# A change to a kernel

A Trainium2 kernel in Tile. Each change is traced through the code before it is run; then its result is given, and at the end why.

## The inputs

From the reference program:

~~~python
D_MODEL = 1024
BATCH = 1
SEQ = 512
DEPTH = 1
CHUNK = 64
EPS = 1e-6
D_MIX = D_MODEL
D_A = D_MIX // 2
A_HEADS = 4
A_HEAD_DIM = D_A // A_HEADS
GMLP_BLOCK = 128
D_B = D_MIX - D_A
B_HEADS = 4
B_KEY_DIM = D_B // B_HEADS
B_VAL_DIM = D_B // B_HEADS
D_BK = B_HEADS * B_KEY_DIM
D_BV = B_HEADS * B_VAL_DIM
D_IN = 2 * D_A + 2 * D_BK + 2 * D_BV
N_GROUPS = 4
EXPERTS_PER_GROUP = 8
N_EXPERTS = N_GROUPS * EXPERTS_PER_GROUP
TOP_K_IN_GROUP = 2
D_EXPERT = D_MODEL // 2
MOE_BLOCK = 256
DEPTH_2 = 2
N_MIXERS = 4
CONV_WIDTH = 3
CONV_DIM = D_MODEL
DIL_WINDOWS = (128, 512, 2048)
DIL_RATES = (1, 4, 16)
DIL_HEADS = 8
DIL_HEAD_DIM = D_MODEL // DIL_HEADS
DIL_DIM = DIL_HEADS * DIL_HEAD_DIM
SWA_HALF = 128
SWA_Q_HEADS = 16
SWA_KV_HEADS = 4
SWA_HEAD_DIM = 64
SWA_DIM = SWA_Q_HEADS * SWA_HEAD_DIM
DIFF_HEADS = 8
DIFF_HEAD_DIM = D_MODEL // (2 * DIFF_HEADS)
DIFF_DIM = DIFF_HEADS * 2 * DIFF_HEAD_DIM
Q_BLOCK = 128
ROPE_THETA = 10000.0
NORM_EPS = 1e-6
SUBLN_EPS = 1e-5
def setup_inputs(seed=0):
    out = dict(first_inputs(seed))
    for name, value in second_inputs(seed + 1).items():
        if name != "x":
            out[name + "_2"] = value
    return out
def setup_inputs(seed=0):
    import zlib
    import numpy as np
    out = dict(_drawn_inputs(seed))
    spreads = {}
    factors = {'gmlp_v_gain': 2.936,
     'hgrn_lower_bounds': 4.022,
     'b_group_router': 6.424,
     'b_expert_router': 3.454,
     'norm_g_2': 5.666,
     'final_g_2': 2.822}
    for name, (base, spread) in spreads.items():
        noise = np.random.default_rng([zlib.crc32(name.encode()), seed]).standard_normal(out[name].shape)
        drawn = base * np.exp(spread * noise) if base else spread * noise
        out[name] = __import__('jax').numpy.asarray(drawn.astype(out[name].dtype))
    for name, factor in factors.items():
        out[name] = (out[name] * factor).astype(out[name].dtype)
    return out
~~~

## The kernel

This version passes the check below. Parts that the changes do not touch are left out, as marked.

~~~python
from collections import deque
from itertools import count
from functools import partial
from contextlib import ExitStack
import concourse.bass as bass
import concourse.tile as tile
from concourse import mybir
from concourse._compat import with_exitstack
F32 = mybir.dt.float32
F32R = mybir.dt.float32r
BF = mybir.dt.bfloat16
I32 = mybir.dt.int32
AF = mybir.ActivationFunctionType
OP = mybir.AluOpType
AX = mybir.AxisListType
PSUM = bass.MemoryType.PSUM
S, D = 512, 1024
KT = D // 128
NT = S // 128
NE, NG, EPG = 32, 4, 8
CAP = 64
NEXTRA = 8
FIXED = 4
BIGS, MIDS = 2, 14
SIZES = (2, 2, 4, 1, 2, 2, 2, 4, 1, 2, 2, 2, 4, 2)
NU = len(SIZES)
MORE = 7
def units():
    places = {1: list(range(FIXED, FIXED + BIGS)), 4: list(range(FIXED + BIGS + MIDS, NE)),
              2: list(range(FIXED)) + list(range(FIXED + BIGS, FIXED + BIGS + MIDS))}
    of = [tuple(places[n].pop(0) for _ in range(n)) for n in SIZES]
    return of, {i: 128 * u + 128 // len(x) * e for u, x in enumerate(of) for e, i in enumerate(x)}
UNITS, FIRST = units()
HEADS = 8
EPS = 1e-6
BIG = 1.0e6
NEG = -1.0e30
SLOTS = 23
SCRATCH = 2048
# ... lines 40 to 48 left out
):
    nc = tc.nc
    V, A, P, T = nc.vector, nc.scalar, nc.gpsimd, nc.tensor
    dbg = dbg or {}
    cp = ctx.enter_context(tc.tile_pool(name="const", bufs=1))
    wp = ctx.enter_context(tc.tile_pool(name="big", bufs=SLOTS))
    sp = ctx.enter_context(tc.tile_pool(name="small", bufs=2))
    pp = ctx.enter_context(tc.tile_pool(name="psum", bufs=8, space=PSUM))
# ... lines 57 to 59 left out
    def W(shape, dt=F32, name="w"):
        if name in fixed:
            return fixed[name]
        live[0] += 1
        return wp.tile(shape, dt, tag="w", name=name)
    def free(*ts):
        if not fixed:
            live[0] -= len(ts)
    def bank(shape=(128, 512), name="ps"):
        return pp.tile(list(shape), F32, tag="b", name=name)
    def mm(o, l, r, start, stop):
        T.matmul(o, l, r, start=start, stop=stop)
# ... lines 72 to 75 left out
    def want(src, shape, cut=True):
        specs.append((src, shape, cut))
        return len(specs) - 1
    def emit_load():
        j = at["load"]
        src, shape, _ = specs[j]
        if callable(src):
            src = src()
        loaded[j] = W(shape, name="ld")
        wlive[0] += 0 if specs[j][2] else 1
        nc.sync.dma_start(loaded[j] if specs[j][2] else loaded[j].rearrange("p k f -> p (k f)"), src)
        at["load"] = j + 1
    def emit_split(cuts=1):
# ... lines 89 to 91 left out
        _, shape, cut = specs[j]
# ... lines 93 to 106 left out
    def pump():
        while (at["load"] < min(len(specs), at["limit"]) and at["load"] - at["split"] < at["depth"]
               and live[0] < SLOTS - at["reserve"] and wlive[0] < at["most"]):
            emit_load()
    def presplit():
        j = at["split"]
        if j < at["load"] and j < at["taken"] + at["ahead"] and live[0] < SLOTS - 1 and specs[j][2]:
            for _ in emit_split():
                pass
    def get(j):
        while at["split"] <= j:
            for _ in emit_split():
                pass
        at["taken"] = j + 1
        return parts.pop(j) if specs[j][2] else loaded.pop(j)
    side, back = deque(), deque()
    def step(queue):
        while queue:
            try:
                next(queue[0])
                return
            except StopIteration:
                queue.popleft()
    def drain(queue=side):
        while queue:
            step(queue)
    def feat_spec(src, c0):
        return want(src[:, c0:c0 + 256].rearrange("(k p) f -> p k f", p=128), [128, 8, 256])
    def tok_spec(src, c0, order=(0, 1)):
        return [want(src[a * 512:(a + 1) * 512, c0:c0 + 512].rearrange("(k p) f -> p k f", p=128),
                     [128, 4, 512]) for a in order]
    xr = x[0].rearrange("(t p) d -> p t d", p=128)
    h = cp.tile([128, NT, D], F32, name="h")
# ... lines 140 to 157 left out
    ident = cp.tile([128, 128], F32, name="ident")
    ones = cp.tile([128, NE], F32, name="ones")
    def differences(t):
        P.iota(t, pattern=[[1, 128]], base=0, channel_multiplier=-1, allow_small_or_imprecise_dtypes=True)
        return t
    jp = differences(sp.tile([128, 512], F32, name="jp", tag="sq")[:, :128])
    V.tensor_scalar(ident, jp, 0.0, None, op0=OP.is_equal)
    mhalf = cp.tile([128, 8], F32, name="mhalf")
    V.memset(mhalf, -0.5)
    def rstd(out, ss, n, eps, w):
        P.tensor_scalar(out, ss, 1.0 / n, eps, op0=OP.mult, op1=OP.add)
        P.tensor_tensor(out, out, mhalf[:, :w], op=OP.pow)
    class Split:
        def __init__(self):
            self.t = {}
        def quad(self, a):
            if a not in self.t:
                self.t[a] = [W([128, 4, 512], F32R, name=n) for n in ("ah", "al")]
            return self.t[a]
        def __getitem__(self, k):
            hi, lo = self.quad(k // 4)
            return hi[:, k % 4, :], lo[:, k % 4, :]
        def free(self):
            for t in self.t.values():
                free(*t)
    def sumsq(t, src, out, junk):
        if t % 4 == 2:
            V.scalar_tensor_tensor(junk[:, 1, :], src, 1.0, src, op0=OP.mult, op1=OP.mult, accum_out=out)
        else:
            A.activation(junk[:, 0, :], src, AF.Square, accum_out=out)
    def turn_split(dst, half, t, src, order=False):
        turn_low(*turn_high(dst, half, t, src, order))
    def turn_low(lo, p3, hi):
        V.tensor_tensor(lo, p3, hi.bitcast(F32), op=OP.subtract)
    def turn_high(dst, half, t, src, order=False):
        pt = bank()
        for k in range(4):
            T.transpose(pt[:, k * 128:(k + 1) * 128], src[:, k * 128:(k + 1) * 128], ident)
        return high_of(dst, half, t, pt, order)
    def high_of(dst, half, t, pt, order=False):
        hi, lo = dst.quad(half)
        if order:
            p3 = pt.rearrange("p (k i c) -> p k c i", k=4, c=4)
            hi, lo = (a.rearrange("p k (c i) -> p k c i", c=4)[:, :, :, 32 * t:32 * t + 32] for a in (hi, lo))
        else:
            p3 = pt.rearrange("p (k s) -> p k s", k=4)
            hi, lo = (a[:, :, t * 128:(t + 1) * 128] for a in (hi, lo))
        A.activation(hi, p3, AF.Copy)
        return lo, p3, hi
    LB, NB2, BS, NGC, BM, CK, CC, FG = 0, 8, 16, 20, 36, 84, 108, 116
    NROW = 124
    rows = sp.tile([128, 512], F32, name="rows", tag="sg")[:NROW, :128]
    cols = cp.tile([128, NROW], F32, name="cols")
    ph = ExitStack()
    hp_ = ph.enter_context(tc.tile_pool(name="phase1", bufs=1))
    smask = hp_.tile([128, 512], F32, name="smask")
    cm_f = hp_.tile([128, 128], F32, name="cm_f")
    cmask = hp_.tile([128, 128], I32, name="cmask")
    sv = hp_.tile([128, 4, 2, 4], F32, name="sv")
    so = hp_.tile([128, 4, 4, 2], F32, name="so")
    dec = hp_.tile([128, 4, 8], F32, name="dec")
    dlast = hp_.tile([128, 4, 8], F32, name="dlast")
    lbt = hp_.tile([128, 6, 4], F32, name="lbt")
    lb, oml = lbt[:, 0, :], lbt[:, 1, :]
    RUN = 6
    def run_group(ps, terms, first=True, last=True):
        terms = list(terms)
        for n, (l, r) in enumerate(terms):
            mm(ps, l, r, first and n == 0, last and n == len(terms) - 1)
            if n % RUN == RUN - 1:
                yield
    def passes(pairs):
        for lh, ll, rh, rl in pairs:
            yield lh, rh
            yield lh, rl
            yield ll, rh
    def feat_job(j, act, evac, m0):
        hi, lo = get(j)
        for m in range(2):
            ps = bank()
            c = slice(m * 128, (m + 1) * 128)
            yield from run_group(ps, passes(
                (hi[:, k, c], lo[:, k, c], *act[k]) for k in range(KT)))
            evac(m0 + m, ps)
        free(hi, lo)
    def half_pass(ps, w, act, t, a, first, last):
        c = slice(t * 128, (t + 1) * 128)
        return run_group(ps, passes(
            (act[4 * a + k][0][:, c], act[4 * a + k][1][:, c], w[0][:, k, :], w[1][:, k, :])
            for k in range(4)), first, last)
    def tok_job(js, act, evac, order=(0, 1)):
        ps = {}
        for n, a in enumerate(order):
            w = get(js[n])
            for t in range(NT):
                if n == 0:
                    ps[t] = bank()
                yield from half_pass(ps[t], w, act, t, a, n == 0, n == 1)
                if n == 1:
                    evac(t, ps[t])
            free(*w)
    def half_job(j, act, evac, a):
        w = get(j)
        for t in range(NT):
            ps = bank()
            yield from half_pass(ps, w, act, t, a, True, True)
            evac(t, ps)
        free(*w)
    def tile_job(js, act, evac, order=(0, 1)):
        wts = [get(j) for j in js]
        for t in range(NT):
            ps = bank()
            for n, a in enumerate(order):
                yield from half_pass(ps, wts[n], act, t, a, n == 0, n == 1)
            evac(t, ps)
        free(*[b for w in wts for b in w])
    def drive(gen, every=2, back_every=2):
        n = 0
        for _ in gen:
            n += 1
            pump()
            presplit()
            if n % every == 0:
                step(side)
            if n % back_every == 0:
                step(back)
    mods = {}
    def mod_task(l, eng):
        acc = W([128, 2, D], name="acc")
        m = cp.tile([128, 24], F32, name=f"mod{l}")
        wms = deque()
        todo = [(part, n) for part in range(3) for n in range(4)]
        def load(part, n):
            wm = W([128, 2, D], name="wm")
            eng.dma_start(wm, w_mod_2[l, n * 256:(n + 1) * 256, part * D:(part + 1) * D]
                          .rearrange("(k p) f -> p k f", p=128))
            wms.append(wm)
        load(*todo[0])
        for i, (part, n) in enumerate(todo):
            if i + 1 < len(todo):
                load(*todo[i + 1])
            yield
            wm = wms.popleft()
            dst = acc[:, part % 2, :]
            for k in range(2):
                s = cs[:, 2 * n + k:2 * n + k + 1]
                if n + k == 0:
                    V.tensor_scalar(dst, wm[:, k, :], s, None, op0=OP.mult)
                else:
                    V.scalar_tensor_tensor(dst, wm[:, k, :], s, dst, op0=OP.mult, op1=OP.add)
                yield
            free(wm)
            if n == 3:
                for _ in range(3):
                    yield
                pc = bank()
                for j in range(8):
                    mm(pc[:, j:j + 1], dst[:, j * 128:(j + 1) * 128], ones[:, 0:1], True, True)
                b = BM + 24 * l + 8 * part
                V.tensor_tensor(m[:, 8 * part:8 * part + 8], pc[:, :8], cols[:, b:b + 8], op=OP.add)
                yield
        V.scalar_tensor_tensor(m[:, 8:16], m[:, 8:16], 1.0, cols[:, NGC + 8 * l:NGC + 8 * l + 8],
                               op0=OP.add, op1=OP.mult)
        mods[l] = (m[:, 0:8], m[:, 8:16], m[:, 16:24])
        free(acc)
        yield
    def bc_row(vec, dst):
        for a in range(2):
            pt = bank()
            for k in range(4):
                T.transpose(pt[:, k * 128:(k + 1) * 128], vec[:, 4 * a + k:4 * a + k + 1].to_broadcast([128, 128]), ident)
            A.activation(dst[:, a * 512:(a + 1) * 512], pt, AF.Copy)
    def load_row(src):
        t = W([128, 2, D], name="row")
        nc.scalar.dma_start(t[:, 0, :], src.to_broadcast([128, D]))
        return t
    cs = cp.tile([128, 8], F32, name="cs")
    xs = [W([128, 2, D], name="xs") for _ in range(2)]
    junk = W([128, 2, D], name="junk")
    ss1 = cp.tile([128, 8], F32, name="ss1")
    nT = Split()
    def norm1(t):
        x_t = xs[t // 2][:, t % 2, :]
        sumsq(t, h[:, t, :], ss1[:, t:t + 1], junk)
        rstd(ss1[:, 4 + t:5 + t], ss1[:, t:t + 1], D, EPS, 1)
        V.scalar_tensor_tensor(x_t, h[:, t, :], ss1[:, 4 + t:5 + t], g1[:, 0, :], op0=OP.mult, op1=OP.mult)
    def turn1(t):
        for half in range(2):
            turn_split(nT, half, t, xs[t // 2][:, t % 2, half * 512:(half + 1) * 512])
    for pos, n, ap in (
            [(LB, 8, hgrn_lower_bounds.rearrange("l (r c) -> (l r) c", c=128)),
             (NB2, 8, norm2_gain[0].rearrange("(r c) -> r c", c=128)),
             (BS, 4, gmlp_b_s[0]),
             (NGC, 16, norm_g_2.rearrange("l (r c) -> (l r) c", c=128))]
            + [(BM + 24 * l, 24, b_mod_2[l].rearrange("(r c) -> r c", c=128)) for l in range(2)]
            + [(CK, 24, conv_k_2[0].rearrange("j (r c) -> (j r) c", c=128)),
               (CC, 8, c_2[0].rearrange("(r c) -> r c", c=128)),
               (FG, 8, final_gain.rearrange("(r c) -> r c", c=128))]):
        nc.sync.dma_start(rows[pos:pos + n, :], ap)
    rowg = W([128, 4, 512], name="rowg")
    ws = rowg[:, 2, :].rearrange("p (g j) -> p g j", g=4)
    wsT = rowg[:, 3, :].rearrange("p (g j) -> p g j", g=4)
    nc.sync.dma_start(rowg[:, 0, :], gmlp_v_gain[0:1, :].to_broadcast([128, 512]))
    nc.sync.dma_start(rowg[:, 1, :], hgrn_out_gain[0:1, :].to_broadcast([128, 512]))
    nc.sync.dma_start(ws, gmlp_w_s[0].rearrange("g i j -> i g j"))
    pump()
    norm1(0)
    turn1(0)
    norm1(1)
    for _ in emit_split(2):
        pass
    turn1(1)
    at["ahead"] = 0
    def start():
        for t in range(2, NT):
            norm1(t)
        yield
        for t in range(2, NT):
            turn1(t)
            yield
            yield
            at["ahead"] = t - 1
        V.memset(ones, 1.0)
        pc = bank()
        T.transpose(pc[:, :NROW], rows, ident[:NROW, :NROW])
        V.tensor_copy(cols, pc[:, :NROW])
        V.memset(smask, 1.0)
        V.memset(smask.rearrange("p (c s) -> p c s", s=64)[:, :, 0:1], 0.0)
        V.tensor_scalar(cm_f, jp, 0.0, None, op0=OP.is_ge)
        V.memset(cm_f[0:64, 64:128], 0.0)
        V.tensor_copy(cmask, cm_f)
        pw = bank()
        for g in range(4):
            T.transpose(pw[:, g * 128:(g + 1) * 128], ws[:, g, :], ident)
        V.tensor_copy(rowg[:, 3, :], pw)
        V.memset(wsT[64:128, :, 0:64], 0.0)
        r0, r1 = cols[:, LB:LB + 4], cols[:, LB + 4:LB + 8]
        V.tensor_tensor(lbt[:, 0, :], r0, r1, op=OP.max)
        V.tensor_tensor(lbt[:, 1, :], r0, lbt[:, 0, :], op=OP.subtract)
        V.tensor_tensor(lbt[:, 2, :], r1, lbt[:, 0, :], op=OP.subtract)
        A.activation(lbt[:, 3:5, :], lbt[:, 1:3, :], AF.Exp)
        V.tensor_tensor(lbt[:, 4, :], lbt[:, 3, :], lbt[:, 4, :], op=OP.add)
        V.reciprocal(lbt[:, 5, :], lbt[:, 4, :])
        V.tensor_tensor(lbt[:, 0, :], lbt[:, 3, :], lbt[:, 5, :], op=OP.mult)
        V.tensor_scalar(lbt[:, 1, :], lbt[:, 0, :], -1.0, 1.0, op0=OP.mult, op1=OP.add)
        A.activation(cs, cols[:, CC:CC + 8], AF.Sigmoid)
        V.tensor_tensor(cs, cs, cols[:, CC:CC + 8], op=OP.mult)
        back.append(mod_task(0, P))
    side.append(start())
    IV = W([128, 4, 512], name="iv")
    def ev_i(t, ps):
        A.activation(IV[:, t, :], ps, AF.Copy)
    drive(tok_job(j_i, nT, ev_i), every=1)
    drain()
    free(*xs, junk, g1)
    HA, HB = {}, {}
    HO = W([128, 4, 512], name="ho")
    def ev_f(m, ps):
        F, K = HA[m // 2][:, m % 2, :], HA[m // 2][:, 2 + m % 2, :]
        A.activation(F, ps, AF.Sigmoid)
        V.tensor_scalar(F, F, oml[:, m:m + 1], lb[:, m:m + 1], op0=OP.mult, op1=OP.add)
        V.tensor_scalar(K, F, -1.0, 1.0, op0=OP.mult, op1=OP.add)
    def ev_q(m, ps):
        Q = HB[m // 2][:, m % 2, :]
        A.activation(Q, ps, AF.Sigmoid)
        V.tensor_tensor(Q, ps, Q, op=OP.mult)
    def ch(ap):
        return ap.rearrange("p (c s) -> p c s", s=64)
    hgrn_done = []
    def hgrn(a):
        ha, hb = HA[a], HB[a]
        hc = W([128, 4, 512], name="hc")
        F, K, Q, B, BMt, E2 = ([t[:, i + l, :] for l in range(2)]
                               for t, i in ((ha, 0), (ha, 2), (hb, 0), (hb, 2), (hc, 0), (hc, 2)))
        E1 = F
        A.activation(ha[:, 0:2, :], ha[:, 0:2, :], AF.Ln)
        for l in range(2):
            V.tensor_tensor_scan(B[l], smask, F[l], 0.0, op0=OP.mult, op1=OP.add)
            V.tensor_tensor(ch(BMt[l]), ch(B[l]), ch(B[l])[:, :, 31:32].to_broadcast([128, 8, 64]), op=OP.subtract)
        yield
        A.activation(ha[:, 0:2, :], hc[:, 0:2, :], AF.Exp)
        A.activation(hc[:, 2:4, :], hc[:, 0:2, :], AF.Exp, scale=-1.0)
        for l in range(2):
            A.activation(dec[:, 2 * a + l, :], ch(B[l])[:, :, 63], AF.Exp)
            A.activation(dlast[:, 2 * a + l, :], ch(BMt[l])[:, :, 63], AF.Exp)
        A.activation(hb[:, 2:4, :], hb[:, 2:4, :], AF.Exp)
        hd = W([128, 4, 512], name="hd")
        P.memset(hd[:, 0:2, :], 0.0)
        yield
        V.tensor_tensor(hc[:, 2:4, :], hc[:, 2:4, :], ha[:, 2:4, :], op=OP.mult)
        V.tensor_tensor(ha[:, 0:2, :], ha[:, 0:2, :], hb[:, 0:2, :], op=OP.mult)
        for l in range(2):
            V.tensor_tensor(ch(BMt[l]), ch(E2[l]), dlast[:, 2 * a + l, :, None].to_broadcast([128, 8, 64]), op=OP.mult)
        P.tensor_tensor(hb[:, 2:4, :], hb[:, 2:4, :], hb[:, 0:2, :], op=OP.mult)
        for _ in range(8):
            yield
        SC, KDT = ([hd[:, i + l, :] for l in range(2)] for i in (0, 2))
        ST = W([128, 2, 8, 128], name="st")
        for l in range(2):
            ps = bank()
            for n in range(4):
                c = slice(n * 128, (n + 1) * 128)
                mm(ps[:, c], E2[l][:, c], E1[l][:, c], True, True)
            pk = bank()
            for n in range(4):
                c = slice(n * 128, (n + 1) * 128)
                T.transpose(pk[:, c], BMt[l][:, c], ident)
            for n in range(4):
                c = slice(n * 128, (n + 1) * 128)
                V.copy_predicated(SC[l][:, c], cmask, ps[:, c])
            A.activation(KDT[l], pk, AF.Copy)
            yield
        free(ha, hc)
        yield
        for l in range(2):
            m = 2 * a + l
            e = slice(m * 128, (m + 1) * 128)
            us = [bank(), bank()]
            for n in range(7):
                r = slice((n % 2) * 64, (n % 2) * 64 + 64)
                mm(us[n % 2][:, (n // 2) * 128:(n // 2 + 1) * 128], KDT[l][r, (n // 2) * 128:(n // 2 + 1) * 128],
                   IV[r, n // 2, e], True, True)
            st = ST[:, l]
            for n in range(7):
                u = us[n % 2][:, (n // 2) * 128:(n // 2 + 1) * 128]
                if n == 0:
                    V.tensor_copy(st[:, 1, :], u)
                else:
                    V.scalar_tensor_tensor(st[:, n + 1, :], st[:, n, :], dec[:, m, n:n + 1], u,
                                           op0=OP.mult, op1=OP.add)
            yield
        for _ in range(2 + a):
            yield
        po_ = []
        for l in range(2):
            m = 2 * a + l
            e = slice(m * 128, (m + 1) * 128)
            st = ST[:, l]
            po = bank()
            for n4 in range(4):
                c = slice(n4 * 128, (n4 + 1) * 128)
                if n4:
                    mm(po[:, c], SC[l][:, c], IV[:, n4, e], True, False)
                else:
                    for b in range(2):
                        mm(po[64 * b:64 * b + 64, c], SC[l][:, b * 64:(b + 1) * 64], IV[:, n4, e], True, b == 0)
                for n in range(max(2 * n4, 1), 2 * n4 + 2):
                    b = n % 2
                    mm(po[64 * b:64 * b + 64, c], B[l][:, n * 64:(n + 1) * 64], st[:, n, :], False, True)
            po3 = po.rearrange("p (t e) -> p t e", e=128)
            sq = sp.tile([128, 512], F32, name="sq", tag="sq")
            A.activation(sq, po, AF.Square)
            V.tensor_reduce(so[:, m, :, 0], sq.rearrange("p (t e) -> p t e", e=128), axis=AX.X, op=OP.add)
            rstd(so[:, m, :, 1], so[:, m, :, 0], 128, EPS, 4)
            po_.append(po3)
            yield
        for l in range(2):
            m = 2 * a + l
            e = slice(m * 128, (m + 1) * 128)
            V.tensor_tensor(HO[:, :, e], po_[l], so[:, m, :, 1:2].to_broadcast([128, 4, 128]), op=OP.mult)
        e = slice(a * 256, (a + 1) * 256)
        P.tensor_tensor(HO[:, :, e], HO[:, :, e], rowg[:, 1:2, e].to_broadcast([128, 4, 256]), op=OP.mult)
        free(hb, hd, ST)
        hgrn_done.append(a)
    for a in range(2):
        HA[a] = W([128, 4, 512], name="ha")
        drive(feat_job(j_f[a], nT, ev_f, 2 * a), every=1)
        HB[a] = W([128, 4, 512], name="hb")
        drive(feat_job(j_q[a], nT, ev_q, 2 * a), every=1)
        side.append(hgrn(a))
    GV = W([128, 4, 512], name="gv")
    def ev_v(t, ps):
        gv = GV[:, t, :]
        A.activation(gv, ps, AF.Gelu)
        sq = sp.tile([128, 512], F32, name="sq", tag="sq")
        A.activation(sq, gv, AF.Square)
        V.tensor_reduce(sv[:, t, 0, :], sq.rearrange("p (g e) -> p g e", e=128), axis=AX.X, op=OP.add)
        rstd(sv[:, t, 1, :], sv[:, t, 0, :], 128, EPS, 4)
        if t:
            scale_v(t - 1)
    def scale_v(t):
        g3 = GV[:, t, :].rearrange("p (g e) -> p g e", e=128)
        V.tensor_tensor(g3, g3, sv[:, t, 1, :, None].to_broadcast([128, 4, 128]), op=OP.mult)
        P.tensor_tensor(GV[:, t, :], GV[:, t, :], rowg[:, 0, :], op=OP.mult)
    drive(tok_job(j_v, nT, ev_v), every=1)
    MX = W([128, 4, 512], name="mx")
    def gmlp_mix():
        scale_v(NT - 1)
        yield
        for n in range(4):
            pm = bank()
            for g in range(4):
                c = slice(g * 128, (g + 1) * 128)
                mm(pm[:, c], wsT[:, g, :], GV[:, n, c], True, True)
            V.tensor_tensor(MX[:, n, :].rearrange("p (g e) -> p g e", e=128),
                            pm.rearrange("p (g e) -> p g e", e=128),
                            cols[:, BS:BS + 4, None].to_broadcast([128, 4, 128]), op=OP.add)
            yield
        free(GV)
    side.append(gmlp_mix())
    cT = Split()
    def ev_g(t, ps):
        while len(hgrn_done) < 2:
            step(side)
        sg = sp.tile([128, 512], F32, name="sg", tag="sg")
        A.activation(sg, ps, AF.Sigmoid)
        V.tensor_tensor(sg, sg, ps, op=OP.mult)
        V.tensor_tensor(HO[:, t, :], HO[:, t, :], sg, op=OP.mult)
        side.append(cat_b(t))
    def cat_b(t):
        yield
        turn_split(cT, 1, t, HO[:, t, :])
        if t == NT - 1:
            free(HO)
    drive(tok_job(j_g, nT, ev_g), every=1)
    free(IV)
    def add_o(c):
        def add(t, ps):
            V.tensor_tensor(h[:, t, c * 512:(c + 1) * 512], h[:, t, c * 512:(c + 1) * 512], ps, op=OP.add)
        return add
    for c in range(2):
        drive(half_job(j_o[1, c], cT, add_o(c), 1), every=1)
    free(*cT.t.pop(1))
    def cat_a(t):
        yield
        turn_split(cT, 0, t, MX[:, t, :])
        yield
    def ev_u(t, ps):
        gu = sp.tile([128, 512], F32, name="gu", tag="sg")
        A.activation(gu, ps, AF.Gelu)
        V.tensor_tensor(MX[:, t, :], MX[:, t, :], gu, op=OP.mult)
        side.append(cat_a(t))
    drive(tok_job(j_u, nT, ev_u), every=1)
    nT.free()
    free(rowg)
    jw = {}
    ids = {}
    def id_of(i):
        if i not in ids:
            ids[i] = (nc.sync if i < NE else P).value_load(xi[0:1, i:i + 1], min_val=0, max_val=NE - 1)
        return ids[i]
    def weights_of(n, i, a):
        src = (w_gate, w_up, w_down)[n]
        src = src[0, i:i + 1] if i < FIXED else src[0, bass.ds(id_of(i), 1)]
        src = src.rearrange("o (q j) f -> q (o j f)", q=128)
        return src[:, a * 2048:(a + 1) * 2048]
    for unit_ in UNITS:
        for n in range(3):
            for a in range(2):
                for i in unit_:
                    jw[n, i, a] = want(partial(weights_of, n, i, a), [128, 4, 512], False)
    def moe_get(j):
        at["split"] = at["taken"] = j + 1
        while at["load"] <= j:
            emit_load()
        return loaded.pop(j)
    ph.close()
    ph = ExitStack()
    rp = ph.enter_context(tc.tile_pool(name="phase2", bufs=1))
    def small(shape, name, dt=F32):
        return rp.tile(shape, dt, name=name)
    wr = small([128, KT, NG + NE], "wr", F32)
    rbias = small([128, NG + NE], "rbias", F32)
    dec = small([128, NE], "dec", F32)
    P.iota(dec, pattern=[[-1, NE]], base=100, channel_multiplier=0, allow_small_or_imprecise_dtypes=True)
    io256 = small([128, 256], "io256", F32)
    P.iota(io256.rearrange("p (e s) -> p e s", e=FIXED), pattern=[[S, FIXED], [1, CAP]], base=0, channel_multiplier=0,
           allow_small_or_imprecise_dtypes=True)
    pcol = small([128, NU + NEXTRA], "pcol", F32)
    P.iota(pcol, pattern=[[128, NU + NEXTRA]], base=0, channel_multiplier=1, allow_small_or_imprecise_dtypes=True)
    ones_b = small([128, 128], "ones_b", BF)
    V.memset(ones_b, 1.0)
    tri_b = small([128, 128], "tri_b", BF)
    V.tensor_scalar(tri_b, differences(sp.tile([128, 512], F32, name="jp", tag="sq")[:, :128]), 0.0, None, op0=OP.is_gt)
    P.dma_start(wr[:, :, 0:NG], w_group_router[0].rearrange("(k p) g -> p k g", p=128))
    P.dma_start(wr[:, :, NG:], w_expert_router[0].rearrange("(k p) g -> p k g", p=128))
    P.dma_start(rbias[:, 0:NG], b_group_router[0:1, :].to_broadcast([128, NG]))
    P.dma_start(rbias[:, NG:], b_expert_router[0:1, :].to_broadcast([128, NE]))
    n2c = cols[:, NB2:NB2 + 8]
    n2p = small([128, KT], "n2p")
    P.dma_start(n2p, norm2_gain[0].rearrange("(q j) -> q j", j=KT))
    V.tensor_tensor(wr, wr, n2c[:, :, None].to_broadcast([128, KT, NG + NE]), op=OP.mult)
    hH = [W([128, 2, D], F32R, name="hH") for _ in range(2)]
    hL = [W([128, 2, D], F32R, name="hL") for _ in range(2)]
    ss2 = small([128, 3, NT], "ss2")
    lg = small([128, NT, NG + NE], "lg")
    def bc(ap, shape):
        return ap.to_broadcast(shape)
    gl = lg[:, :, 0:NG]
    el = lg[:, :, NG:]
    q1 = small([128, 8, NT], "q1")
    gm, gs, gi, w1, w2, tq = (q1[:, n, :] for n in range(6))
    ii, mx = small([128, 2, NT], "ii"), small([128, 2, NT], "mx")
    ga, gb = small([128, NG], "ga"), small([128, NT, NG], "gb")
    ea, eb = small([128, NE], "ea"), small([128, 2, NE], "eb")
    on1 = small([128, 2, NT, NE], "on1", BF)
    mb = small([128, NT, NE], "mb", BF)
    rk = small([128, 2, NT], "rk")
    sl, ov = small([128, 2, NT], "sl"), small([128, 2, NT], "ov")
    LG = {}
    def logits(t):
        if t not in LG:
            LG[t] = bank()
        return LG[t][:, :NG + NE]
    def select(t):
        def first_max(src, w, m, place, have=False):
            tmp = eb[:, 0, :w]
            if not have:
                V.tensor_reduce(m, src, axis=AX.X, op=OP.max)
            V.scalar_tensor_tensor(tmp, src, m, dec[:, :w], op0=OP.is_equal, op1=OP.mult)
            V.tensor_reduce(place, tmp, axis=AX.X, op=OP.max)
        c = slice(t, t + 1)
        V.scalar_tensor_tensor(lg[:, t, :], logits(t), ss2[:, 2, c], rbias, op0=OP.mult, op1=OP.add)
        first_max(gl[:, t, :], NG, gm[:, c], gi[:, c])
        V.tensor_scalar(ga, dec[:, :NG], gi[:, c], NEG, op0=OP.not_equal, op1=OP.mult)
        V.tensor_tensor_reduce(ea.rearrange("p (g e) -> p g e", e=EPG), el[:, t, :].rearrange("p (g e) -> p g e", e=EPG),
                               bc(ga[:, :, None], [128, NG, EPG]), 1.0, 3 * NEG, OP.add, OP.max, mx[:, 0, c])
        yield
        first_max(ea, NE, mx[:, 0, c], ii[:, 0, c], True)
        V.tensor_scalar(on1[:, 0, t, :], dec, ii[:, 0, c], None, op0=OP.is_equal)
        V.scalar_tensor_tensor(ea, on1[:, 0, t, :], 2 * NEG, ea, op0=OP.mult, op1=OP.add)
        yield
        first_max(ea, NE, mx[:, 1, c], ii[:, 1, c])
        V.scalar_tensor_tensor(mb[:, t, :], dec, ii[:, 1, c], on1[:, 0, t, :], op0=OP.is_equal, op1=OP.add)
        V.tensor_scalar(on1[:, 1, t, :], dec, ii[:, 1, c], None, op0=OP.is_equal)
        V.tensor_scalar(sl[:, :, t], ii[:, :, t], -float(S), 100.0 * S, op0=OP.mult, op1=OP.add)
    def rank(t):
        pr = bank()
        for u in range(t + 1):
            mm(pr[:, :NE], ones_b if u < t else tri_b, mb[:, u, :], u == 0, u == t)
        for n in range(2):
            V.scalar_tensor_tensor(eb[:, 1, :], on1[:, n, t, :], 1.0, pr[:, :NE], op0=OP.mult, op1=OP.mult,
                                   accum_out=rk[:, n, t:t + 1])
        V.tensor_tensor(sl[:, :, t], sl[:, :, t], rk[:, :, t], op=OP.add)
    def one_hots(t, og, s, eng):
        a, b = og[:, 1, t, :], og[:, 0, t, :]
        io = io256[:, 0:og.shape[3]]
        if eng is V:
            V.tensor_scalar(a, io, s[:, 0, t:t + 1], None, op0=OP.is_equal)
            V.scalar_tensor_tensor(b, io, s[:, 1, t:t + 1], a.bitcast(F32), op0=OP.is_equal, op1=OP.add)
        else:
            eng.tensor_scalar(a, io, s[:, 0, t:t + 1], None, op0=OP.is_equal)
            eng.tensor_scalar(b, io, s[:, 1, t:t + 1], None, op0=OP.is_equal)
            eng.tensor_tensor(b, a.bitcast(F32), b.bitcast(F32), op=OP.add)
    def weights():
        V.tensor_tensor(gb, gl, bc(gm[:, :, None], [128, NT, NG]), op=OP.subtract)
        A.activation(gb, gb, AF.Exp)
        V.tensor_tensor(tq, mx[:, 1, :], mx[:, 0, :], op=OP.subtract)
        A.activation(w2, tq, AF.Exp)
        V.tensor_reduce(gs, gb, axis=AX.X, op=OP.add)
        V.tensor_scalar(w1, w2, 1.0, None, op0=OP.add)
        V.tensor_tensor(w1, w1, gs, op=OP.mult)
        V.reciprocal(w1, w1)
        V.tensor_tensor(w2, w2, w1, op=OP.mult)
    def route_turn(t, a):
        c = slice(a * 512, (a + 1) * 512)
        sq = sp.tile([128, 512], F32, name="sq", tag="sq")
        A.activation(sq, h[:, t, c], AF.Square, accum_out=ss2[:, a, t:t + 1])
        pt = bank()
        for k in range(4):
            T.transpose(pt[:, k * 128:(k + 1) * 128], h[:, t, (4 * a + k) * 128:(4 * a + k + 1) * 128], ident)
        nr = sp.tile([128, 4, 128], F32, name="nr", tag="sg")
        A.activation(nr, pt.rearrange("p (k s) -> p k s", k=4), AF.Copy)
        if a:
            r = ss2[:, 2, t:t + 1]
            P.tensor_tensor(r, ss2[:, 0, t:t + 1], ss2[:, 1, t:t + 1], op=OP.add)
            rstd(r, r, D, EPS, 1)
        return nr
    def route(t, a, nr):
        for k in range(4):
            mm(logits(t), nr[:, k, :], wr[:, 4 * a + k, :], a + k == 0, a * k == 3)
        if a:
            r = ss2[:, 2, t:t + 1]
            H, L = hH[t // 2][:, t % 2, :], hL[t // 2][:, t % 2, :]
            H4, L4 = (a_.rearrange("p (j q) -> p q j", j=KT) for a_ in (H, L))
            h4 = h[:, t, :].rearrange("p (q j) -> p q j", j=KT)
            A.activation(H4, h4, AF.Copy, scale=r)
            work = select(t)
            for n in range(3):
                later(n, next, work, None)
            def low():
                V.scalar_tensor_tensor(L4, h4, r, H4.bitcast(F32), op0=OP.mult, op1=OP.subtract)
            later(2, low)
    at["depth"], at["reserve"], at["most"] = 30, 0, 12
    OG = {0: W([128, 2, NT, 256], F32R, name="og")}
    due, clock, order = [], [0], count()
    def later(n, fn, *args):
        due.append((clock[0] + n, next(order), fn, args))
    def tick(n=1):
        clock[0] += n
        while due and min(due)[0] <= clock[0]:
            d = min(due)
            due.remove(d)
            d[2](*d[3])
    def turn_then_route(t, a):
        later(1, route, t, a, route_turn(t, a))
        if a:
            later(5, rank, t)
            if t < NT - 1:
                later(5, one_hots, t, OG[0], sl, P)
    def last_job():
        wts = [get(j_o[0, c]) for c in range(2)]
        for t in range(NT):
            for c in range(2):
                ps = bank()
                for n, _ in enumerate(half_pass(ps, wts[c], cT, t, 0, True, True)):
                    yield
                    if n:
                        add_o(c)(t, ps)
                    tick()
                later(1, turn_then_route, t, c)
        free(*[b for w in wts for b in w])
# ... lines 770 to 780 left out
    PX = [bank() for _ in range(KT // 2)]
    def first_gather(ts, ks):
        for k in ks:
            for t in ts:
                for n, src in enumerate((hH, hL)):
                    mm(PX[k // 2][:, 256 * (k % 2):256 * (k % 2) + 256], src[t // 2][:, t % 2, k * 128:(k + 1) * 128],
                       OG[0][:, 0, t, :], k % 2 + t + n == 0, k % 2 + t + n == NT + 1)
# ... lines 788 to 794 left out
    RW = None
    def rows_of(n, src):
        pt = bank()
        for t in range(NT):
            T.transpose(pt[:, t * 128:(t + 1) * 128], bc(src[:, t:t + 1], [128, 128]), ident)
        if n % 2:
            A.activation(RW[:, n, :], pt, AF.Copy)
        else:
            V.tensor_copy(RW[:, n, :], pt)
    at["reserve"], at["most"], at["limit"] = 0, 17, len(specs) + 3
    pump()
    XT, OT, OHT = {}, {}, {}
    wsl = small([128, 2, NU + NEXTRA], "wsl")
    s256 = small([128, 2, NT], "s256")
    def first_rows():
        for a in range(2):
            ks = range(4 * a, 4 * a + 4)
            first_gather((NT - 1,), ks)
            for k in ks:
                A.activation(XT[0][:, k, :], PX[k // 2][:, 256 * (k % 2):256 * (k % 2) + 256], AF.Copy,
                             scale=n2p[:, k:k + 1])
            if a:
                free(OG.pop(0))
                at["most"] = 15
            yield
    def gathering(q, n=256):
        V.tensor_scalar(s256, sl, -float(n * q), None, op0=OP.add)
        if n == 256:
            og = W([128, 2, NT, n], F32R, name="og")
        else:
            og = gx[:, 0:2, :].rearrange("p a (t s) -> p a t s", t=NT)
            XT[q // 2] = fixed["ms"][:, 2:4, :].rearrange("p a (k s) -> p (a k) s", k=NT)
# ... lines 827 to 832 left out
        X = XT[q] if n == 256 else XT[q // 2]
# ... lines 834 to 846 left out
    def pair_codes(p):
        tmp = sp.tile([128, 512], F32, name="tmp", tag="sq")
        oht = sp.tile([128, 512], F32R, name="oht", tag="sg")
        pc = pcol[:, p:p + 1]
        V.tensor_scalar(tmp, RW[:, 0, :], pc, None, op0=OP.is_equal)
        V.scalar_tensor_tensor(oht, RW[:, 1, :], pc, tmp, op0=OP.is_equal, op1=OP.add)
        for c in range(2):
            V.scalar_tensor_tensor(tmp, RW[:, c, :], pc, RW[:, 2 + c, :], op0=OP.is_equal, op1=OP.mult,
                                   accum_out=wsl[:, c, p:p + 1])
        V.tensor_tensor(wsl[:, 0, p:p + 1], wsl[:, 0, p:p + 1], wsl[:, 1, p:p + 1], op=OP.add)
        OHT[p] = oht
    def unit(p, fetch, ne, drop=False, prev=None, then=None, own=None, meanwhile=None, after=None, between=(), tail=None):
        X = XT[p // 2]
        off = (p % 2) * 128 if p < NU else 0
        w = 128 // ne
        if own is None:
# ... lines 863 to 867 left out
        def wfree(ws):
            if p < NU:
                n = len({id(w) for w in ws})
                wlive[0] -= n
                free(*[None] * n)
                pump()
        pg, pu = bank(), bank()
        for n, ps in enumerate((pg, pu)):
# ... lines 876 to 905 left out
        for _ in ahead or ():
            pass
        O = W([128, 2, D], F32R, name="O")
# ... lines 909 to 928 left out
    def spread(p, t, a):
        pb = bank()
        for n in range(2):
            mm(pb, OHT[p][:, t * 128:(t + 1) * 128], OT[p][n][:, a * 512:(a + 1) * 512], n == 0, n == 1)
        return pb
    def combine(p, halves=(0, 1)):
        for t in range(NT):
            for a in halves:
                add_o(a)(t, spread(p, t, a))
        if halves[-1] == 1:
            free(OT.pop(p)[2])
    def listed(u):
        one = {}
        def fetch(n, e, a):
            if e < len(UNITS[u]):
                one[0] = moe_get(jw[n, UNITS[u][e], a])
            return one[0]
        return fetch
    xi = small([1, NE + 17], "xi", I32)
    def count_more():
        cnt, key, rank_, tab, cap, xb, xs_, tmp = (wr[:, n, 0:NE] for n in range(8))
        place = io256[:, 0:NE]
        NL = NE - FIXED
        def half(dt=F32):
            return sp.tile([128, 512], F32, name="x3", tag="sg")
        def spread_(a, axis, n):
            return (a[:, None, :] if axis else a[:, :, None]).to_broadcast([a.shape[0], n, NE])
        V.tensor_copy(cnt, pr[:, :NE])
        V.scalar_tensor_tensor(key, cnt, 64.0, dec, op0=OP.mult, op1=OP.add)
# ... lines 958 to 973 left out
        V.tensor_scalar(tab, rank_, float(CAP), float(off[0]), op0=OP.mult, op1=OP.add)
# ... lines 975 to 981 left out
        V.tensor_scalar(cap, rank_, float(BIGS), float(CAP), op0=OP.is_lt, op1=OP.mult)
        V.tensor_scalar(tmp, rank_, float(BIGS + MIDS), -CAP / 2.0, op0=OP.is_ge, op1=OP.mult)
        V.scalar_tensor_tensor(cap, cap, float(CAP), tmp, op0=OP.add, op1=OP.add)
        V.memset(cap[:, 0:FIXED], float(CAP))
        V.tensor_tensor(cnt, cnt, cap, op=OP.subtract)
        V.tensor_scalar(xb, cnt, 0.0, None, op0=OP.is_gt)
# ... lines 988 to 990 left out
        V.tensor_tensor(xb, xs_, xb, op=OP.subtract)
# ... lines 992 to 1006 left out
        V.tensor_tensor(over, rk8, over, op=OP.subtract)
        V.tensor_scalar(more_, more_, float(CAP), 128.0 * NU, op0=OP.mult, op1=OP.add)
        V.tensor_tensor(more_, more_, over, op=OP.add)
        V.tensor_scalar(beyond, over, 0.0, None, op0=OP.is_ge)
        V.tensor_tensor(sl8, sl8, rk8, op=OP.add)
        V.tensor_tensor(more_, more_, sl8, op=OP.subtract)
        V.tensor_tensor(more_, more_, beyond, op=OP.mult)
        V.tensor_tensor(sl8, sl8, more_, op=OP.add)
        P.iota(io256, pattern=[[1, 256]], base=0, channel_multiplier=0, allow_small_or_imprecise_dtypes=True)
    def dynamic(j):
        for e in range(2):
            id_of(NE + 2 * j + e)
        def fetch(n, e, a):
            t = bufs[0]
            bufs.rotate(-1)
            P.dma_start(t.rearrange("p k f -> p (k f)"), weights_of(n, NE + 2 * j + e, a))
            return t
        return fetch
    def more(j):
        for _ in gathering(NU + j, 128):
            pass
        unit(NU + j, dynamic(j), 2, True)
        combine(NU + j)
    def first_codes():
        nonlocal RW
        RW = W([128, 4, 512], name="RW")
        weights()
        for n, src in enumerate((sl[:, 0, :], sl[:, 1, :], w1, w2)):
            rows_of(n, src)
        pair_codes(0)
# ... lines 1037 to 1044 left out
    ss0 = cp.tile([128, 3, KT], F32, name="ss0")
    ent = cp.tile([128, 3, KT], F32, name="ent")
    def square(src, out, scale=1.0):
        sq = sp.tile([128, 2, 512], BF, name="sq", tag="sq").rearrange("p a b -> p (a b)")
        A.activation(sq[:, :src.shape[1]], src, AF.Square, scale=scale, accum_out=out)
    HB, HS, WQ = {}, [], []
    def so_far(ks):
        for k in ks:
            HB[k] = bank()
            for t in range(NT):
                T.matmul(HB[k][:, t * 128:(t + 1) * 128], h[:, t, k * 128:(k + 1) * 128], ident, start=t == 0,
                         stop=False, is_transpose=True)
    def entry_gains():
        g = cols[:, FG:FG + 8]
        V.tensor_tensor(ent[:, 0, :], g, mods[0][1], op=OP.mult)
        V.tensor_tensor(ent[:, 1, :], g, g, op=OP.mult)
        V.tensor_scalar(ent[:, 1, :], ent[:, 1, :], EPS, 1.0 / D, op0=OP.add, op1=OP.mult)
        V.memset(ent[:, 2, :], 0.5)
        P.tensor_tensor(ent[:, 1, :], ent[:, 1, :], ent[:, 2, :], op=OP.pow)
        V.memset(ent[:, 2, :], 1.0 / 32)
    def entering(p, half):
# ... lines 1066 to 1069 left out
        O = OT[p][2]
# ... lines 1071 to 1079 left out
    def turned(t, x_t, r, shift, order=False):
        for a in range(2):
            c = slice(a * 512, (a + 1) * 512)
            V.scalar_tensor_tensor(x_t[:, c], x_t[:, c], r, shift[:, c], op0=OP.mult, op1=OP.add)
        return [turn_high(hT, a, t, x_t[:, a * 512:(a + 1) * 512], order) for a in range(2)]
    firsts = []
    def first_high(n):
        j = j_c[0][n]
        while at["load"] <= j:
            emit_load()
        raw, hi, lo = loaded.pop(j), W(specs[j][1], F32R, name="hi"), W(specs[j][1], F32R, name="lo")
        firsts.append((hi, lo, raw))
        A.activation(hi, raw, AF.Copy)
    def first_low(n, r):
        hi, lo, raw = firsts[n]
        V.tensor_tensor(lo[:, r], raw[:, r], hi[:, r].bitcast(F32), op=OP.subtract)
        if r.stop == KT:
            free(raw)
    CV = {}
    def ev_conv(j, g):
        def ev(m, ps):
# ... lines 1101 to 1112 left out
            elif g == 2:
                V.tensor_tensor(cv, ps, cv, op=OP.mult)
            else:
                A.activation(t, ps, AF.Silu)
                V.tensor_tensor(cv, cv, t, op=OP.mult)
# ... lines 1118 to 1123 left out
    for p in range(NU):
# ... lines 1125 to 1130 left out
        elif p < NU - 1:
            unit(p, listed(p), ne, p % 2, p - 1, p // 2 + 1 if p % 2 else None)
        else:
            unit(p, listed(p), ne, p % 2, tail=entering,
                 between=(partial(combine, p - 1, (0,)), partial(combine, p - 1, (1,)), partial(so_far, range(4)),
# ... lines 1136 to 1161 left out
    rp = ph.enter_context(tc.tile_pool(name="phase3", bufs=1))
# ... lines 1163 to 1168 left out
    def half_tokens(u, g, w, ev, order=False):
        def cut(a):
            return a.rearrange("p (c j) -> p c j", c=4)[:, :, 64 * u:64 * u + 64] if order else a[:, 256 * u:256 * u + 256]
        hi, lo = w
        for m in range(2):
# ... lines 1174 to 1185 left out
    ps = bank()
# ... lines 1187 to 1191 left out
    def add_late():
        t, a = late.pop(0)
        add_o(a)(t, spread(p, t, a))
    def keep_late(n):
        t, a = late.pop(0)
        kept.append((t, a, WQ[1][:, n, :]))
        A.activation(kept[-1][2], spread(p, t, a), AF.Copy)
    for _ in range(2):
# ... lines 1200 to 1212 left out
    def scaled(k):
        x_ = HS[k // 4][:, k % 4, :]
        V.tensor_tensor(x_, x_, pr, op=OP.mult)
        A.activation(hT[k][0], x_, AF.Identity, bias=mods[0][0][:, k:k + 1])
# ... lines 1217 to 1236 left out
    for _ in emit_split(2):
# ... lines 1238 to 1267 left out
    def mask_task():
        rope = W([128, 4, 512], name="rope")
        jp = differences(rp.tile([128, 128], F32, name="jp"))
# ... lines 1271 to 1273 left out
        pc = rp.tile([128, 3], F32, name="pc")
# ... lines 1275 to 1280 left out
        md = sp.tile([128, 512], F32, name="md", tag="sg")
# ... lines 1282 to 1285 left out
        V.tensor_scalar(mi, jp, 0.25, None, op0=OP.mult)
# ... lines 1287 to 1304 left out
    for j in range(4):
        for g in range(0 if j else 2, 4):
            drive(feat_job(j_c[j][g], hT, ev_conv(j, g), 0), every=2)
    drain()
    hT.free()
    def gated(l, gb):
        bc_row(mods[l][2], gb)
        def add(t, c, ps):
            tm = sp.tile([128, 512], F32, name="sg", tag="sg")[:, :c.stop - c.start]
            V.tensor_tensor(tm, ps, gb[:, c], op=OP.mult)
            V.tensor_tensor(h[:, t, c], h[:, t, c], tm, op=OP.add)
        return add
# ... lines 1317 to 1323 left out
    ss1 = rp.tile([128, NT, 3], F32, name="ss1")
    def turn_late(t):
        for low in turned(t, xs[t // 2][:, t % 2, :], ss1[:, t, 2:3], mrow[:, 1, :], True):
            later(1, turn_low, *low)
    def ev_co(a, t, ps):
        c = slice(a * 512, (a + 1) * 512)
        add0(t, c, ps)
        s = ss1[:, t, :]
        square(h[:, t, c], s[:, a:a + 1])
        V.tensor_tensor(xs[t // 2][:, t % 2, c], h[:, t, c], mrow[:, 0, c], op=OP.mult)
        if a == 1:
            P.tensor_tensor(s[:, 2:3], s[:, 0:1], s[:, 1:2], op=OP.add)
            rstd(s[:, 2:3], s[:, 2:3], D, EPS, 1)
            later(4, turn_late, t)
    def ticking(gen):
        for _ in gen:
            tick()
            yield
# ... lines 1342 to 1349 left out
    QK, ZV = {}, {}
    SCALE = 128.0 ** -0.5
    def ev_rope(hp, g, kq):
        def ev(m, ps):
            def order(a):
                return a if kq else a.rearrange("p (c b i) -> p c b i", c=4, b=4)
            dst = QK[hp, g][:, (1 + m if kq else 3 * m), :]
            if not kq:
                dst = dst.rearrange("p (b c i) -> p c b i", b=4, c=4)
            sw = sp.tile([128, 512], F32, name="sq", tag="sq")
            A.activation(sw[0:64], ps[64:128], AF.Copy)
            A.activation(sw[64:128], ps[0:64], AF.Copy)
            V.tensor_tensor(dst, order(ps), order(rope[:, 0, :]), op=OP.mult)
            P.tensor_tensor(sw, sw, rope[:, 1, :], op=OP.mult)
            V.tensor_tensor(dst, dst, order(sw), op=OP.add)
        return ev
    def v_job(hp):
        hi, lo = get(j_d[hp][6])
        v = ZV[hp][:, 2:4, :].rearrange("p a (b f) -> p (a b) f", b=2)
        for t in range(NT):
            ps = bank()
            c = slice(t * 128, (t + 1) * 128)
            yield from run_group(ps[:, :256], passes(
                (hT[k][0][:, c], hT[k][1][:, c], hi[:, k, :], lo[:, k, :])
                for k in range(KT)))
            A.activation(v[:, t, :], ps[:, :256], AF.Copy)
        free(hi, lo)
    def ev_z(hp):
        def ev(m, ps):
            A.activation(ZV[hp][:, m, :], ps, AF.Silu)
        return ev
    st8 = rp.tile([128, 4, 8], F32, name="st8")
# ... lines 1382 to 1398 left out
    VN = {}
    def select(hp):
        v = ZV[hp][:, 2:4, :].rearrange("p a (b f) -> p (a b) f", b=2)
        vn = W([128, 4, 256], name="vn")
        for n in range(4):
            for c in range(4):
                for d, j, w in ([(0, 32 * n - 16, 32)] if n else [(0, 112, 16), (16, 0, 16)]):
                    nc.sync.dma_start(vn[32 * c + d:32 * c + d + w, n, :], v[j:j + w, c, :])
        return vn
    def attend(hp):
# ... lines 1409 to 1428 left out
        def norm(i):
            p, st = at_[:, i % 4, :], st8[:, i % 4, :]
            V.reciprocal(st[:, 4:5], st[:, 3:4])
            V.tensor_tensor(p[:, 256:384], p[:, 256:384], p[:, 384:512], op=OP.add)
            V.tensor_scalar(p[:, 0:384], p[:, 0:384], st[:, 4:5], None, op0=OP.mult)
        def turn(i):
            m, b = divmod(i, 4)
            if b == 0:
                pT[m] = W([128, 4, 384], name="pT")
            pt = bank()
            for j in range(3):
                T.transpose(pt[:, j * 128:(j + 1) * 128], at_[:, i % 4, j * 128:(j + 1) * 128], ident)
            A.activation(pT[m][:, b, :], pt[:, 0:384], AF.Copy)
        def values(m, vn):
# ... lines 1443 to 1451 left out
            y = sp.tile([128, 512], F32, name="sq", tag="sq")
# ... lines 1453 to 1501 left out
    ssf = rp.tile([128, NT, 8], F32, name="ssf")
    outr = out[0].rearrange("(t p) d -> p t d", p=128)
    def ev_do(n, c, t, ps):
# ... lines 1505 to 1508 left out
        if n:
            P.tensor_scalar(s[:, 2 + n:3 + n], s[:, n:n + 1], s[:, 1 + n if n > 1 else 0:][:, 0:1], EPS * (n == 1),
                            op0=OP.add, op1=OP.add)
        if c.stop == D:
# ... lines 1513 to 1519 left out
    def late_job(js, act):
        wts = [get(j) for j in js]
        for t in range(NT):
            c = slice(t * 128, (t + 1) * 128)
            for u in range(2 if t == NT - 1 else 1):
                n = 256 if t == NT - 1 else 512
                ps = bank()[:, :n]
                f = slice(u * n, u * n + n)
# ... lines 1528 to 1534 left out
        ps = [bank() for _ in range(NT)]
# ... lines 1536 to 1550 left out
_INS = ['x', 'norm1_gain', 'w_in', 'gmlp_v_gain', 'gmlp_w_s', 'gmlp_b_s', 'hgrn_lower_bounds',
# ... lines 1552 to 1555 left out
def _rope_tables():
    import numpy as np
    inv = np.float32(10000.0) ** (-np.arange(0, 128, 2, dtype=np.float32) / np.float32(128))
    ang = np.arange(S, dtype=np.float32)[:, None] * inv[None, :].astype(np.float32)
    order = np.arange(S).reshape(128, 4).T.reshape(-1)
    c, s = np.cos(ang)[order].T, np.sin(ang)[order].T
    return (np.ascontiguousarray(np.concatenate([c, c], 0), np.float32),
            np.ascontiguousarray(np.concatenate([-s, s], 0), np.float32))
def kernel(**inputs):
# ... lines 1565 to 1572 left out
    for name, a in given.items():
        arrays[f"in_{name}_dram"] = a
        args.append(nc.dram_tensor(f"in_{name}_dram", a.shape, mybir.dt.from_np(a.dtype),
                                   kind="ExternalInput").ap())
    args.append(nc.dram_tensor("out_0_dram", (1, S, D), F32, kind="ExternalOutput").ap())
# ... lines 1578 to 1582 left out
~~~

## The check

Each version is built for the chip and then run in the instruction-level simulator with its race detector on. The run must end, and the outputs must be finite and agree with the reference within bounds. A version can fail by a data race, a semaphore race, a deadlock, NaN or inf, wrong values, a read of memory that it has not written, or a refusal by the build. The simulator fills memory that was never written with NaN and refuses most reads of bytes that still belong to an earlier tile. Tile gives a tile its slot at its first write; tiles of one tag take their slots in the order in which the code first writes them, while other ready work may be reordered; a deadlock over slots is found when the kernel is built.

## Change 1, to the kernel above

~~~diff
--- before.py
+++ after.py
@@ -458,15 +458,18 @@
             for n in range(4):
                 c = slice(n * 128, (n + 1) * 128)
                 mm(ps[:, c], E2[l][:, c], E1[l][:, c], True, True)
+            for n in range(4):
+                c = slice(n * 128, (n + 1) * 128)
+                V.copy_predicated(SC[l][:, c], cmask, ps[:, c])
+            yield
+        yield
+        for l in range(2):
+            yield
             pk = bank()
             for n in range(4):
                 c = slice(n * 128, (n + 1) * 128)
                 T.transpose(pk[:, c], BMt[l][:, c], ident)
-            for n in range(4):
-                c = slice(n * 128, (n + 1) * 128)
-                V.copy_predicated(SC[l][:, c], cmask, ps[:, c])
             A.activation(KDT[l], pk, AF.Copy)
-            yield
         free(ha, hc)
         yield
         for l in range(2):
@@ -486,7 +489,7 @@
                     V.scalar_tensor_tensor(st[:, n + 1, :], st[:, n, :], dec[:, m, n:n + 1], u,
                                            op0=OP.mult, op1=OP.add)
             yield
-        for _ in range(2 + a):
+        for _ in range(3 + 2 * a):
             yield
         po_ = []
         for l in range(2):
@@ -565,7 +568,8 @@
         V.tensor_tensor(HO[:, t, :], HO[:, t, :], sg, op=OP.mult)
         side.append(cat_b(t))
     def cat_b(t):
-        yield
+        for _ in range(5 if t < 2 else 3):
+            yield
         turn_split(cT, 1, t, HO[:, t, :])
         if t == NT - 1:
             free(HO)
~~~

### Trace

1. The diff, hunk by hunk.
 - `hgrn` scores: `copy_predicated` now directly follows the score matmuls. The transposes into `pk` and the copy to `KDT` move to a second loop with a leading `yield`. `free(ha, hc)` comes later. PSUM tag "b" and W tiles `hc`, `hd` are touched.
 - `hgrn` wait before `po`: `2 + a` becomes `3 + 2 * a`.
 - `cat_b`: one `yield` becomes 5 for t < 2, else 3, before `turn_split(cT, 1, ...)`.

2. Do the moved scores lose an operand? `SC` is zeroed by `P.memset(hd[:, 0:2, :], 0.0)` earlier and then predicated from `ps`. `BMt[l]` is the `dlast` product written before the eight yields; nothing between the loops rewrites `hc[:, 0:2]`. `KDT` is written before the `us` matmuls read it. The data survive the move.

3. Do banks suffice? One pass of either new loop opens one bank, where the old pass opened two. Later `us` needs two and `po_` holds two. A `tok_job` holds four, and `mod_task` may add one. The total is 7 of 8, so the move itself closes no cycle.

4. Do W slots hold? While `hgrn(0)` is at its transposes: IV, rowg, HO, four of `nT`, HA0, HB0, hc, hd, ST, HA1, HB1 make 14. `acc` and two `wm` make 17, and a hi/lo pair makes 19 of 23. `pump` stops on `live[0]`. `emit_split` is partly left out, so only the printed gates are used here.

5. Generator lengths. Old `hgrn` yields 1+1+8+2+1+2+(2+a)+2: 19 for a=0, 20 for a=1. New: 1+1+8+2+1+2+1+2+(3+2a)+2: 23 for a=0, 25 for a=1. One more `next` ends each, and `step` pops it and advances the following generator in the same call.

6. Side steps, numbered from the append of `hgrn(0)`. `feat_job` has 24 matmuls per m, a yield every 6, two m: 8 yields. So f[1] takes steps 1-8 and q[1] 9-16. `half_pass` has 12 matmuls, 2 yields; `tok_job` has 16. The v job takes 17-32, the g job 33-48. `ev_g(0)` runs after step 42, and t = 1, 2, 3 after 44, 46, 48.

7. Old schedule. `hgrn(0)` ends at 20 and `hgrn(1)` at 40, where `gmlp_mix` (5 yields) gets its first `next`. It ends at 45, where `cat_b(0)` starts. The turn for t=0 is emitted at 46, t=1 at 47, t=2 at 48, t=3 at 50. The o job begins after 48 and reads t=3 only after 54. Each turn precedes its readers, which agrees with a passing kernel.

8. New schedule. `hgrn(0)` ends at 24, where `hgrn(1)` gets its first of 26 `next`s. By 42 it has had 19. `ev_g(0)` runs `while len(hgrn_done) < 2: step(side)`: seven forced steps, the last of which starts `gmlp_mix`. Is HO complete there? The final `P.tensor_tensor(HO...)` is emitted before `hgrn_done.append(a)`, so yes. Then `gmlp_mix` uses 43-46 and ends at 47, where `cat_b(0)` takes its first yield. At 48 it takes its second.

9. Does anything force the turns before the o job? After `drive(tok_job(j_g, nT, ev_g), every=1)` comes `free(IV)`, which only counts, and then `drive(half_job(j_o[1, c], cT, add_o(c), 1), every=1)`. No `drain()` stands between. `half_job` at t=0 issues six matmuls before its first yield, with `act[4 * a + k][0][:, c]`, a=1, columns 0:128 of quad 1.

10. Who has written those bytes? Only `high_of` and `turn_low`, through `turn_split(cT, 1, 0, ...)`. `cat_b(0)` reaches its turn on its sixth `next`, step 52, after the matmuls before steps 49 and 50 are emitted. `cT.t` has no key 1 yet, so `__getitem__` itself creates `ah` and `al`, and `T.matmul` reads them with no earlier write.

11. Could Tile's ordering rescue this? Dependencies follow the order in which the code emits accesses, so the later turn becomes a write after a read, never the source of it. Middle and last: t=1 is read from before step 51, while its turn is at 57. t=2 is read from before 53 and turned at 60. t=3 is read from before 55 and turned at 63. All four token blocks are read too early for c=0.

12. Weighing: moved scores, banks and slots show no fault on the printed lines. The `cT` quad-1 read before any write is fixed by generator counts and holds on every schedule. The forecast is a read of memory never written; a complaint from the build about the slotless tile would be another face of the same fault.

Verdict before the run: it reads memory that it has not written, or goes out of bounds (chance of passing: 4 in 100).

### Result

The version read memory that it had not written, or went out of bounds.

~~~text
RuntimeError: Attempt to read data for sbuf tensor ah_1207 (id: 109) accessed memory that's potentially conflicting with
  - gv_683 (line 64, id: 73)
~~~

## Trying a fix

Steps 9 and 10 found it: `ah_1207` (id 109) is the high half of `cT` quad 1, read by the o job before its turn. `gv_683` (line 64, id 73) is the earlier tile whose bytes it meets. The turns must be emitted before `half_job`.

~~~diff
--- before.py
+++ after.py
@@ -576,4 +576,5 @@
     drive(tok_job(j_g, nT, ev_g), every=1)
     free(IV)
+    drain()
     def add_o(c):
         def add(t, ps):
~~~

`drain()` runs all four `cat_b` generators, so every block of `cT` quad 1 is written before `half_job` reads it, whatever the yield counts. Each turn opens one bank. `ah` and `al` take two W slots just after two weight tiles and `IV` are freed, so the slot total should hold. The moved transposes and the longer waits stay. The remaining risk is a second fault in left-out lines, which looks small. Chance of passing: 91 in 100.

The patched version passed the check.

The run confirms the patch in the simulator; it was not run on a chip. It cures the fault and keeps all hunks, but empties the extra `cat_b` yields still pending after step 48 with no matmul between them, so that overlap in the code's order goes. "The turns must be emitted before `half_job`" is too strong: each block's turn must precede its own first read, which for t=3 comes after step 54. No hunk was tested alone.

## Why change 1 failed

The rule, from the code and the check's description, is that Tile orders a read behind writes already emitted. A side generator's turn must therefore be emitted before the matmuls that use it. No drain protected the o job before the change. The step counts did: a single `yield` in `cat_b` and the shorter `hgrn` put the turn for t=0 at 46, before the first reads.

A chip would be harmed too (not run): by the emitted order, the matmuls multiply stale bytes into `h`.

The trace in hindsight. The forecast was right, by the right cause. Steps 8 to 10 decided it, and they hold in the recount, as do the seven forced steps and the turns at 52, 57, 60 and 63. By count, with the old `hgrn` the first turn would still come at 50, so the `cat_b` delay is enough by itself. The patched version keeps the moved transposes and the longer waits, which settles the doubts of steps 2 to 4 for the simulator. Step 4 rested partly on `emit_split`, partly left out, and counted no raw loads. The message also settles step 12's alternative: it reports a refused read, not a complaint about a tile without a slot.

To carry over. When a change adds yields to a generator that writes operands for a later job, count its side steps to the writing line and compare them with the step at which that job first reads, noting whether a drain stands between.
